# A change to a kernel

A Trainium2 kernel in raw Bass for eight cores. Each change is traced through the code before it is run; then its result is given, and at the end why.

## The inputs

From the reference program:

~~~python
D_MODEL = 2048
BATCH = 1
SEQ = 512
DEPTH = 1
D_A = D_MODEL // 2
D_B = D_MODEL // 2
A_HEADS = 8
A_EXPAND = D_A // A_HEADS
A_DV = D_A // A_HEADS
A_CHUNK = 64
B_HEADS = 16
B_KV_HEADS = 4
B_GROUP = B_HEADS // B_KV_HEADS
B_HEAD_DIM = D_B // B_HEADS
KV_DIM = B_KV_HEADS * B_HEAD_DIM
CMP_BLOCK = 32
CMP_STRIDE = 16
CMP_HIDDEN = 256
SLC_BLOCK = 64
SLC_TOP_N = 16
SLC_WEIGHTS = (1.0, 2.0, 2.0, 2.0, 1.0)
WINDOW = 512
Q_BLOCK = 128
ROPE_THETA = 500000.0
ROPE_DIM = B_HEAD_DIM // 4
D_FF = ((8 * D_MODEL // 3 + 255) // 256) * 256
EPS = 1e-6
NEG_INF = -1e30
FORCE_BONUS = 1e4
IN_SPLITS = (D_A, D_A, D_A, D_A, D_B, KV_DIM, KV_DIM, KV_DIM, KV_DIM, KV_DIM, KV_DIM, 3 * B_HEADS, D_MODEL, D_MODEL)
IN_COLS = 4 * D_A + D_B + 6 * KV_DIM + 3 * B_HEADS + 2 * D_MODEL
kernel_name = "hgrn2_nsa_parallel_hybrid_block"
_drawn_inputs = setup_inputs
def setup_inputs(seed: int = 0) -> dict:
    key = jax.random.key(seed)
    ks = jax.random.split(key, 32)
    L = DEPTH
    def nrm(k, shape, scale):
        return jax.random.normal(k, shape, jnp.float32) * scale
    def gain(k, shape):
        return 1.0 + 0.1 * jax.random.normal(k, shape, jnp.float32)
    flat = CMP_BLOCK * B_HEAD_DIM
    return {
        "x": nrm(ks[0], (BATCH, SEQ, D_MODEL), 1.0),
        "pre_mix_g": gain(ks[1], (L, D_MODEL)),
        "w_in": nrm(ks[2], (L, D_MODEL, IN_COLS), D_MODEL ** -0.5),
        "lb_table": nrm(ks[3], (L + 1, D_A), 0.5),
        "a_norm_g": gain(ks[4], (L, D_A)),
        "cmp_pe_k": nrm(ks[5], (L, CMP_BLOCK, B_HEAD_DIM), 0.1),
        "cmp_w1_k": nrm(ks[6], (L, flat, CMP_HIDDEN), flat ** -0.5),
        "cmp_b1_k": nrm(ks[7], (L, CMP_HIDDEN), 0.01),
        "cmp_w2_k": nrm(ks[8], (L, CMP_HIDDEN, B_HEAD_DIM), CMP_HIDDEN ** -0.5),
        "cmp_b2_k": nrm(ks[9], (L, B_HEAD_DIM), 0.01),
        "cmp_pe_v": nrm(ks[10], (L, CMP_BLOCK, B_HEAD_DIM), 0.1),
        "cmp_w1_v": nrm(ks[11], (L, flat, CMP_HIDDEN), flat ** -0.5),
        "cmp_b1_v": nrm(ks[12], (L, CMP_HIDDEN), 0.01),
        "cmp_w2_v": nrm(ks[13], (L, CMP_HIDDEN, B_HEAD_DIM), CMP_HIDDEN ** -0.5),
        "cmp_b2_v": nrm(ks[14], (L, B_HEAD_DIM), 0.01),
        "w_proj_a": nrm(ks[15], (L, D_A, D_MODEL), D_A ** -0.5),
        "w_proj_b": nrm(ks[16], (L, D_B, D_MODEL), D_B ** -0.5),
        "w_out": nrm(ks[17], (L, D_MODEL, D_MODEL), D_MODEL ** -0.5),
        "post_mix_g": gain(ks[18], (L, D_MODEL)),
        "pre_ffn_g": gain(ks[19], (L, D_MODEL)),
        "w_gate": nrm(ks[20], (L, D_MODEL, D_FF), D_MODEL ** -0.5),
        "w_up": nrm(ks[21], (L, D_MODEL, D_FF), D_MODEL ** -0.5),
        "w_down": nrm(ks[22], (L, D_FF, D_MODEL), D_FF ** -0.5),
        "post_ffn_g": gain(ks[23], (L, D_MODEL)),
    }
def setup_inputs(seed=0):
    import zlib
    import numpy as np
    out = dict(_drawn_inputs(seed))
    spreads = {}
    factors = {'cmp_pe_k': 8.0, 'cmp_b1_k': 64.0, 'cmp_b2_k': 200.0, 'cmp_b1_v': 8.0, 'cmp_b2_v': 8.0}
    for name, (base, spread) in spreads.items():
        noise = np.random.default_rng([zlib.crc32(name.encode()), seed]).standard_normal(out[name].shape)
        drawn = base * np.exp(spread * noise) if base else spread * noise
        out[name] = __import__('jax').numpy.asarray(drawn.astype(out[name].dtype))
    for name, factor in factors.items():
        out[name] = (out[name] * factor).astype(out[name].dtype)
    return out
~~~

## The kernel

This version passes the check below. Parts that the changes do not touch are left out, as marked.

~~~python
from contextlib import ExitStack
import numpy as np
import concourse.bass as bass
from concourse import mybir
F32 = mybir.dt.float32
F32R = mybir.dt.float32r
BF16 = mybir.dt.bfloat16
U32 = mybir.dt.uint32
ALU = mybir.AluOpType
ACT = mybir.ActivationFunctionType
AX = mybir.AxisListType
CORES = 8
P = 128
T = 512
OWN = T // CORES
PAST = T - OWN
D = 2048
DT = D // P
FF = 5632
FT = FF // P
FB = FF // 512
NT = T // P
HEADS = 8
KV = 4
DH = 64
PAIRS = 8
NC = 32
CB = 31
LEVELS = 7
EPS = 1e-6
NEG = -1e30
KB = 1024
UNIT = 1024
SPLIT_RING = 4
LEAD = SPLIT_RING - 1
RAW_BASE = 12 - SPLIT_RING
RAW_MORE = 23
Z_AT = 129.8125
DIRECT_EVERY = 8
ROUNDS = (
# ... lines 41 to 48 left out
ROUND_NAMES = [r[0] for r in ROUNDS]
FILLERS = ["pb0", "pb1", "pb2", "pb3"]
OWN_BANK = {b: 4 - (n + 1) % 2 for n, b in enumerate(FILLERS)}
OWN_BLOCKS = [b for r in ROUNDS for b in r[1] if b[:2] != "w1"] + FILLERS
LATE = ["pa0", "pa1", "pa2", "pa3"]
NEXT_X = ((2,), (3,), (4, 5), (6,), (7,))
FEATURE = ("C", "F0", "F1", "K")
def n_units(name):
    if name[:2] in ("w1", "pa", "pb"):
        return 4
    return FT // 2 if name[0] == "d" else 8
def weight_stream():
    stream, rest = [], []
# ... lines 62 to 75 left out
STREAM = weight_stream()
AT = {s: u for u, s in enumerate(STREAM)}
FIRST_LATE = AT["I1", 7] + 1
DIRECT = [u >= FIRST_LATE and (u - FIRST_LATE) % DIRECT_EVERY == 2 for u in range(len(STREAM))]
SPLIT_UNITS = [u for u in range(len(STREAM)) if not DIRECT[u]]
SPLIT_NO = {u: n for n, u in enumerate(SPLIT_UNITS)}
def turn_places():
    places = {}
    for n, b in enumerate(OWN_BLOCKS):
        end = AT[b, n_units(b) - 1]
        after = [s for s in STREAM[end + 1:] if s[0] in ROUND_NAMES]
        if b[:2] == "qb":
            places[after[1][0], after[1][1], 0] = b
        elif after:
            places[after[0][0], after[0][1], 1] = b
        else:
            places[(OWN_BLOCKS + LATE)[n + 1], 2, 0] = b
    return places
TURN_AT = turn_places()
TURN_LAG, VALUE_LAG = 2, 4
STEPS = 2 * PAIRS
LOGITS_FIRST = ("ma0", "ma1", "ma2", "ma3", "mb0", "mb1")
PARTS = ["wg", "cmp0", "cmp1", "k0", "q", "k1", "k2", "k3"]
SPLIT_AT = {("V", 4): "k0", ("V", 5): "q", ("V", 6): "k1", ("I0", 0): "k2", ("I0", 2): "k3"}
SPREAD_AT = [("o0", q, 0) for q in (4, 5, 6, 7)] + [("g3", q, 0) for q in (4, 5, 6, 7)]
LAST_SCORE, LAST_VALUE = ("I0", 7), ("I1", 1)
LAST_OWN_X = ("mb3", 7)
V_PRE, V_PREF, V_AN, V_L0, V_L1, V_B1K, V_B1V, V_N = 0, 16, 32, 40, 48, 56, 58, 60
K_ID, K_SUM, K_ROT, K_LEV, K_CM, K_C01, K_QC, K_QS, K_CC, K_SC, K_M01, K_N = (
    0, 128, 256, 384, 832, 864, 896, 904, 912, 944, 976, 980)
def step_of(name, q, s):
    if name in ("I0", "I1"):
        return 16 * int(name[1]) + 2 * q + s
    return None
def hybrid_block(nc, w, x_t, x_own, w_gate, vecs, consts, mask, rope_k, pe, w2, b2, g_post, g_postf, out):
    with ExitStack() as ctx:
        def sem(name):
            return ctx.enter_context(nc.semaphore(name))
        base = 16512
        def at(name, shape, dt, kb):
            return nc.alloc_sbuf_tensor_at(name, shape, dt, offset=base + int(kb * KB))
        slot_at = [4 * (SPLIT_RING + r) for r in range(RAW_BASE)] + [48 + 4 * r for r in range(18)] + [121, Z_AT + 44, Z_AT + 48, Z_AT + 68, Z_AT + 74]
        raw = [at(f"w_raw{r}", [P, UNIT], F32, kb) for r, kb in enumerate(slot_at)]
        low = [at(f"w_lo{r}", [P, UNIT], F32R, kb) for r, kb in enumerate(slot_at)]
        whi = [at(f"w_hi{r}", [P, UNIT], F32R, 4 * r) for r in range(SPLIT_RING)]
        XH = at("x_hi", [P, DT, T], F32R, 48)
        XL = at("x_lo", [P, DT, T], F32R, 80)
        XO = at("own_x_parts", [P, DT, P], F32R, 112)
        small_at = [120 * KB]
        def small(name, shape, dt=F32):
            size = int(np.prod(shape[1:])) * (2 if dt == BF16 else 4)
            t = nc.alloc_sbuf_tensor_at(name, shape, dt, offset=base + small_at[0])
            small_at[0] += -(-size // 32) * 32
            assert small_at[0] <= int(Z_AT * KB)
            return t
# ... lines 131 to 148 left out
        KC = small("k_cmp", [DH, KV, NC])
        VC = small("v_cmp", [NC, KV, DH])
# ... lines 151 to 162 left out
        sum_halves = con[:, K_SUM:K_SUM + OWN]
        def z(name, shape, dt, kb):
            return at(name, shape, dt, Z_AT + kb)
        XS = z("x_in", [P, DT, T], F32, 28)
        SS = z("square_sum_x", [P, T], F32, 62)
        SSO = z("square_sum_own", [P, P], F32, 64)
        RSTD = z("rstd_x", [P, T], F32, 60)
        RD = z("rstd_diagonal", [P, NT, P], F32, 66)
# ... lines 171 to 173 left out
        GL = z("gate_logits", [P, 2, 48], F32, 6)
        ob = [z(f"own_out{i}", [P, T], F32, 8 + 2 * i) for i in range(2)]
        SM = z("merge_gates", [P, 2, 4, 4, OWN], F32, 0)
        QA = z("q_a", [P, HEADS, OWN], F32, 62)
        SGA = z("silu_g", [P, HEADS, OWN], F32, 64)
        QT = z("queries", [P, 2 * PAIRS, OWN], F32, 68)
        RT = z("rope_tmp", [P, 4, 8, 8], F32, 76)
        pe2 = z("pe2", [P, 2, 16], F32, 76)
        w2s = z("w2s", [P, 2, 2, DH], F32, 76.5)
        KD = [z("cmp_in_k", [P, KV, T + 2], F32, 28), z("cmp_in_v", [P, KV, T + 2], F32, 36.25)]
        RF = [z("cmp_blocks_k", [P, 16, KV, CB], F32, 44.5), z("cmp_blocks_v", [P, 16, KV, CB], F32, 12)]
        RL = [z("cmp_lo_k", [P, 16, KV, CB], F32R, 44.5), z("cmp_lo_v", [P, 16, KV, CB], F32R, 12)]
        RH = [z("cmp_hi_k", [P, 16, KV, CB], F32R, 52.25), z("cmp_hi_v", [P, 16, KV, CB], F32R, 19.75)]
        CH = z("cmp_hidden_by_block", [KV * CB, 2 * P], F32, 70)
        HG = z("cmp_hidden", [P, 2, KV * CB], F32, 66)
        cmpo = [z("cmp_out_k", [DH, KV, NC], F32, 67), z("cmp_out_v", [DH, KV, NC], F32, 67.5)]
        FS = z("forget", [P, 4, T], F32, 0)
        FK = z("k_rest", [P, 2, T], F32, 28)
        FG = z("decay_rest", [P, PAST + 1], F32, 32)
        LP = z("prefix", [P, HEADS, OWN], F32, 34)
        KF = z("k_own", [P, HEADS, OWN], F32, 36)
        LX = z("suffix", [P, HEADS, OWN], F32, 38)
        QD = z("q_decayed", [P, 2, T // 2], F32, 40)
        KX = z("k_decayed", [P, 2, T], F32, 28)
        EQ = z("decay_q", [P, T // 2], F32, 32)
        EK = z("decay_k", [P, T // 2], F32, 33)
        EB = z("decay_all", [P, HEADS, OWN], F32, 42)
        KDT = z("k_rest_by_token", [P, HEADS, NT, P], F32, 12)
        ATT = z("att", [P, HEADS, OWN], F32, 72)
        IT = z("in_by_token", [P, 2, NT, T], F32, 28)
        ST = z("state", [P, HEADS, P], F32, 52)
        OSQ = z("o_sq", [P, T], F32, 60)
        OD = z("o_rstd_diagonal", [P, 4, P], F32, 18)
        OAF = z("oa", [P, HEADS, OWN], F32, 16)
        OAS = z("oa_parts", [P, HEADS, P], F32R, 52)
        kcs = z("rope_k", [P, 2, T], F32, 52)
        Kb = z("keys", [P, KV, T], F32, 44)
        QH = [z("q_hi_first", [P, PAIRS, OWN], F32R, 76), z("q_hi_second", [P, PAIRS, OWN], F32R, 6)]
        QL = z("q_lo", [P, 2 * PAIRS, OWN], F32R, 68)
        KH = z("keys_hi", [P, T], F32R, 4)
        KS = [z("keys_hi_over_lo", [P, KV, T], F32R, 28), z("keys_lo_over_hi", [P, KV, T], F32R, 44)]
        Vb = z("values", [P, NT, 2, KV, DH], F32, 52)
        PB = [z(f"probs{i}", [P, T], F32, 36 + 2 * i) for i in range(3)]
        PT = [z("probs_t0", [P, NT, P], F32, 42), z("probs_t1", [P, NT, P], F32, 60)]
        PC = z("probs_cmp", [P, PAIRS, NC], F32, 40)
        PCT = z("probs_cmp_t", [NC, PAIRS, P], F32, 72)
        OBF = z("ob", [P, PAIRS, OWN], F32, 66)
        OBS = z("ob_parts", [P, PAIRS, P], F32R, 56)
        YB = z("gated_b", [P, 4, 4, OWN], F32, 12)
        MF = z("merged", [P, 2, 4, OWN], F32, 16)
        MS = z("merged_parts", [P, DT, P], F32R, 20)
        XR = z("x_own", [OWN, D], F32, 28)
        GP = z("g_post", [OWN, D], F32, 36)
        H = z("h", [OWN, D], F32, 56)
        GPF = z("g_postf", [OWN, D], F32, 0)
        XF = z("h_parts", [P, DT, P], F32R, 64)
        HGF = z("h_gained", [P, 2, 4, OWN], F32, 28)
        HS = z("hidden_parts", [P, FT, P], F32R, 12)
        og = [ob[0], ob[1]]
        ou = [z(f"up_out{i}", [P, T], F32, 36 + 2 * i) for i in range(2)]
        SL = z("silu", [P, 2, 4 * OWN], F32, 40)
        HF = z("hidden", [P, 2, 4 * OWN], F32, 42)
        junk = z("junk", [OWN, T], F32, 54)
        Y = z("y", [OWN, D], F32, 36)
        ps = ctx.enter_context(nc.psum_tensor("ps", [P, 8, T], F32))
        x_in = [sem(f"x_in{i}") for i in range(8)]
        landed = [sem(f"unit_landed{r}") for r in range(RAW_BASE)] + x_in
# ... lines 241 to 243 left out
        hi_ready, lo_ready, unit_done, bank_done = sem("hi_ready"), sem("lo_ready"), sem("unit_done"), sem("bank_done")
# ... lines 245 to 274 left out
                             "hg_ready", "h_hi_ready", "h_lo_ready", "rh_half", "rh_ready"))
        gate_out, up_out, gate_turned, up_turned, silu_done, hid_ready, hid_hi, hid_lo = (sem(n) for n in (
            "gate_out", "up_out", "gate_turned", "up_turned", "silu_done", "hid_ready", "hid_hi_ready", "hid_lo_ready"))
        d_out, d_summed, d_sq, d_gained, y_ready, stored = (sem(n) for n in (
            "d_out", "d_summed", "d_sq", "d_gained", "y_ready", "stored"))
        block = ctx.enter_context(nc.Block())
        slot_of, before, use_of = [], [], []
        last, uses = {}, {}
        ring = list(range(RAW_BASE))
        freed = {AT["I1", q]: [RAW_BASE + q, RAW_BASE + 8 + q] for q in range(8)}
        for reader, slots in ((LAST_OWN_X, (16, 17)), (LAST_SCORE, (18, 19, 20, 21)), (LAST_VALUE, (22,))):
            freed[AT[reader]] = [RAW_BASE + r for r in slots] + freed.get(AT[reader], [])
        freed_by = {r: reader for reader, slots in freed.items() for r in slots}
        added = 0
        for u in range(len(STREAM)):
            slots = freed.pop(u - RAW_BASE - added, [])
            ring = slots + ring
            added += len(slots)
            if u == AT["g0", 0]:
                ring.remove(RAW_BASE + 21)
            r = ring.pop(0)
            ring.append(r)
            slot_of.append(r)
            before.append(last.get(r))
            uses[r] = uses.get(r, 1 if RAW_BASE <= r < RAW_BASE + 10 else 0) + 1
            use_of.append(uses[r])
            last[r] = u
        def wait_split(engine, u):
            engine.wait_ge(lo_ready, SPLIT_NO[u] + 1)
        def col(v, k):
            return vec[:, v + k:v + k + 1]
        def flat(t):
            return t.rearrange("p a b -> p (a b)")
        def halves(t, wid):
            v = flat(t[:]).rearrange("p (b h w) -> p b h w", h=2, w=wid)
            return v[:, :, 0, :], v[:, :, 1, :]
        def by_block(t, wid):
            return t.rearrange("p (b w) -> p b w", w=wid)
        def tiles8(t):
            return t.rearrange("p (a b) -> p a b", a=8)
        def tiles4(t):
            return t.rearrange("p (a b) -> p a b", a=4)
        @block.sync
        def _(sp):
            def load(u):
                r = slot_of[u]
                if before[u] is not None:
                    sp.wait_ge(unit_done, before[u] + 1)
                elif r >= RAW_BASE:
                    sp.wait_ge(unit_done, freed_by[r] + 1)
                sp.dma_start(raw[r][:], w[u]).then_inc(landed[r], 16)
            sp.dma_start(vec[:], vecs).then_inc(vec_in, 16)
            for u, (name, q) in enumerate(STREAM):
                if u < 8:
                    sp.dma_start(XS[:, 2 * u:2 * u + 2, :], x_t[2 * u:2 * u + 2].rearrange("k p t -> p k t")).then_inc(x_in[u], 16)
                load(u)
                if u == 8:
                    sp.dma_start(con[:], consts).then_inc(con_in, 16)
                    sp.dma_start(wgf[:], w_gate).then_inc(wg_in, 16)
                if (name, q) == ("C", 7):
                    sp.dma_start(mask_in[:], mask).then_inc(mask_in_s, 16)
            for c in range(4):
                sp.wait_ge(y_ready, c + 1)
                sp.dma_start(out[:, c * T:(c + 1) * T], Y[:, c * T:(c + 1) * T]).then_inc(stored, 16)
            sp.wait_ge(stored, 64)
        @block.gpsimd
        def _(pool):
            pool.dma_start(pe2[:], pe).then_inc(cmp_in, 16)
            pool.dma_start(w2s[:], w2).then_inc(cmp_in, 16)
            pool.dma_start(b2s[:], b2).then_inc(cmp_in, 16)
            def add_squares(g):
                if g <= 2:
                    pool.tensor_tensor(XS[:, 2 * g:2 * g + 2, :], XS[:, 2 * g:2 * g + 2, :], XS[:, 2 * g:2 * g + 2, :], ALU.mult)
                    pool.drain()
                else:
                    pool.wait_ge(sq_done, g - 2)
                if not g:
                    return
                o = pool.tensor_tensor(XS[:, 0:2, :], XS[:, 0:2, :], XS[:, 2 * g:2 * g + 2, :], ALU.add)
                if g == 3:
                    o.then_inc(half_summed, 1)
                else:
                    pool.drain()
            for g in range(8):
                k = slice(2 * g, 2 * g + 2)
                pool.wait_ge(x_lo, 2 * g + 2)
                pool.tensor_copy(XO[:, k, 0:OWN], XH[:, k, PAST:T])
                pool.tensor_copy(XO[:, k, OWN:P], XL[:, k, PAST:T]).then_inc(xo_ready, 1)
                if g <= 2:
                    add_squares(g)
                if g == 4:
                    add_squares(3)
            pool.wait_ge(kd_ready, 8)
            for x in range(2):
                pool.dma_start(KD[x][DH:P, 0::2, 0:T], KD[x][0:DH, 0::2, 1:T + 1]).then_inc(kd_in, 16)
                pool.dma_start(KD[x][0:DH, 1::2, 1:T + 1], KD[x][DH:P, 1::2, 0:T]).then_inc(kd_in, 16)
            pool.wait_ge(unit_done, AT["w1v", 3] + 1)
            pool.dma_start(kcs[:], rope_k).then_inc(kcs_in, 16)
            for kv in range(KV):
                lo, hi = Kb[:, kv, :].bitcast(F32R), KH
                pool.wait_ge(parts_lo, PARTS.index(f"k{kv}") + 1)
                pool.wait_ge(qe_ready, 1)
                pool.dma_start(KS[0][0:DH, kv, :], hi[0:DH]).then_inc(ks_ready, 16)
                pool.dma_start(KS[0][DH:P, kv, :], lo[0:DH]).then_inc(ks_ready, 16)
                pool.wait_ge(ks_ready, 64 * kv + 32)
                pool.dma_start(KS[1][0:DH, kv, :], lo[DH:P]).then_inc(ks_ready, 16)
                pool.wait_ge(ks_ready, 64 * kv + 48)
                pool.dma_start(KS[1][DH:P, kv, :], hi[DH:P]).then_inc(ks_ready, 16)
                pool.wait_ge(ks_ready, 64 * kv + 64)
            pool.wait_ge(ro_done, 1)
            pool.dma_start(XR[:], x_own).then_inc(gp_in, 16)
            pool.dma_start(GP[0:1], g_post).then_inc(gp_in, 16)
            pool.wait_ge(late_taken, 4)
            pool.dma_start(GPF[0:1], g_postf).then_inc(gpf_in, 16)
        @block.tensor
        def _(pe_):
            def mm(o, l, r, start, stop):
                return nc.tensor.matmul(o, l, r, start=start, stop=stop, skip_group_check=True)
            def keep_warm(bank, n):
                for _ in range(n):
                    mm(ps[:, bank, 0:P], ones[:], ones[:], True, True)
            turns = [0]
            def turn_slot():
                pe_.wait_ge(turn_taken, turns[0])
                turns[0] += 1
# ... lines 400 to 425 left out
            def turn_probs(k):
                turn_slot()
                pe_.wait_ge(p_ready, k + 1)
                for c in range(NT):
                    o = nc.tensor.transpose(ps[:, 5, c * P:(c + 1) * P], PB[k % 3][:, c * P:(c + 1) * P], ident)
                o.then_inc(turn_done, 1)
# ... lines 432 to 466 left out
            def states(half):
                pe_.wait_ge(it_ready, half + 1)
                for h in range(4 * half, 4 * half + 4):
                    for c in range(NT):
                        o = mm(ps[:, 6 + half, (h % 4) * P:(h % 4 + 1) * P], KDT[:, h, c, :],
                               IT[:, half, c, (h % 4) * P:(h % 4 + 1) * P], c == 0, c == NT - 1)
                o.then_inc(st_done, 1)
            def turn_kd(h):
                pe_.wait_ge(kd_done, h + 1)
                if h:
                    pe_.wait_ge(kdt_ready, h)
                else:
                    pe_.wait_ge(kc_ready, 1)
                for c in range(NT):
                    o = nc.tensor.transpose(ps[:, 6, c * P:(c + 1) * P], FK[:, h % 2, c * P:(c + 1) * P], ident)
                o.then_inc(kdt_done, 1)
            def turn_hidden(x):
                pe_.wait_ge(hidden_out, x + 1)
                for m in range(2):
                    o = nc.tensor.transpose(ps[:, 6 + x, (2 + m) * P:(2 + m) * P + KV * CB], CH[:, m * P:(m + 1) * P],
                                            ident[0:KV * CB, 0:KV * CB])
                o.then_inc(hidden_turned, 1)
            def compress_out(x):
                pe_.wait_ge(gelu_done, x + 1)
                pe_.wait_ge(cmp_in, 48)
                for m in range(2):
                    o = mm(ps[0:DH, 6 + x, 0:KV * CB], w2s[:, x, m, :], HG[:, m, :], m == 0, m == 1)
                o.then_inc(w2_done, 1)
# ... lines 495 to 633 left out
            def turn_late(n):
                pe_.wait_ge(late_out, n + 1)
                if n == 1:
                    pe_.wait_ge(own_taken, len(OWN_BLOCKS))
                if n >= 2:
                    pe_.wait_ge(late_taken, n - 1)
                for c in range(4):
                    o = mm(ps[:, 2 + n % 2, c * OWN:(c + 1) * OWN], ob[n % 2][:, c * P:(c + 1) * P], sum_halves, True, True)
                o.then_inc(late_turned, 1)
            def spread_gain(n):
                if n < 4:
                    pe_.wait_ge(late_out, 4)
                    pe_.wait_ge(gp_in, 32)
                else:
                    pe_.wait_ge(h_lo, 4)
                    pe_.wait_ge(gpf_in, 16)
                if n % 4 >= 2:
                    pe_.wait_ge(gain_ready, n - 1)
                row, cols = (GP, GPF)[n // 4], slice(n % 4 * T, (n % 4 + 1) * T)
                mm(ps[0:OWN, n // 4 * 2 + n % 2, :], ones[0:1, 0:OWN], row[0:1, cols], True, True).then_inc(gain_spread, 1)
            def sum_out(j):
                pe_.wait_ge(o_out, j + 1)
                if j == 0:
                    pe_.wait_ge(oa_ready, 1)
                if j >= 2:
                    pe_.wait_ge(o_sq, j - 1)
                    pe_.wait_ge(o_gained, j - 1)
                mm(ps[0:OWN, 6 + j % 2, :], sum_halves, ob[j % 2][:], True, True).then_inc(o_summed, 1)
            def turn_gate(j):
                pe_.wait_ge(gate_out, j + 1)
                if j < 2:
                    pe_.wait_ge(o_sq, 4)
                    pe_.wait_ge(o_gained, 4)
                else:
                    pe_.wait_ge(hid_ready, j - 1)
                for c in range(4):
                    o = mm(ps[:, 6 + j % 2, c * OWN:(c + 1) * OWN], og[j % 2][:, c * P:(c + 1) * P], sum_halves, True, True)
                o.then_inc(gate_turned, 1)
            def turn_up(j):
                pe_.wait_ge(up_out, j + 1)
                pe_.wait_ge(silu_done, j + 1)
                for c in range(4):
                    o = mm(ps[:, 6 + j % 2, (4 + c) * OWN:(5 + c) * OWN], ou[j % 2][:, c * P:(c + 1) * P], sum_halves, True, True)
                o.then_inc(up_turned, 1)
            def sum_down(j):
                pe_.wait_ge(d_out, j + 1)
                if j >= 2:
                    pe_.wait_ge(d_sq, j - 1)
                    pe_.wait_ge(d_gained, j - 1)
                mm(ps[0:OWN, 2 + j % 2, :], sum_halves, ob[j % 2][:], True, True).then_inc(d_summed, 1)
            def all_tokens(u, name, q):
                hi_w, lo_w = whi[SPLIT_NO[u] % SPLIT_RING], low[slot_of[u]]
                rnd = ROUND_NAMES.index(name)
                if (name, q) == ("C", 0):
                    for part, (w, x) in enumerate(((hi_w, XH), (hi_w, XL), (lo_w, XH))):
                        if part == 0:
                            pe_.wait_ge(hi_ready, 1)
                            pe_.wait_ge(x_hi, 2)
                        elif part == 1:
# ... lines 693 to 695 left out
                        for k in range(2):
                            for c in range(4):
                                done = mm(ps[:, c, :], w[:, k * T + c * P:k * T + (c + 1) * P], x[:, k, :], part + k == 0, False)
                    done.then_inc(unit_done, 1)
                    return
                for j in range(2):
# ... lines 702 to 707 left out
                    for c in range(4):
# ... lines 709 to 721 left out
                        if k == DT - 1 and c < 3:
                            done.then_inc(bank_done, 1)
                done.then_inc(unit_done, 1)
            def own_tokens(u, name, q, parts, bank, last_q):
                side(name, q, 0)
                if DIRECT[u]:
                    pe_.wait_ge(landed[slot_of[u]], 16 * use_of[u])
                else:
                    wait_split(pe_, u)
                for j in range(2):
                    ws = slice(j * T, (j + 1) * T)
                    k = 2 * q + j
                    end = q == last_q and j == 1
                    if DIRECT[u]:
                        done = mm(ps[:, bank, :], parts[:, k, :].bitcast(F32), raw[slot_of[u]][:, ws], k == 0, end)
                    else:
                        hi_w, lo_w = whi[SPLIT_NO[u] % SPLIT_RING], low[slot_of[u]]
                        mm(ps[:, bank, :], parts[:, k, :], hi_w[:, ws], k == 0, False)
                        done = mm(ps[:, bank, :], parts[:, k, :], lo_w[:, ws], False, end)
                done.then_inc(unit_done, 1)
            def hidden_cmp(u, x, q):
                hi_w, lo_w = whi[SPLIT_NO[u] % SPLIT_RING], low[slot_of[u]]
# ... lines 744 to 749 left out
                for jl in range(4):
# ... lines 751 to 755 left out
                    done = mm(o, lo, hi_w[:, ws], False, j == 15)
                done.then_inc(unit_done, 1)
            pe_.wait_ge(const_ok, 1)
            keep_warm(7, 16)
            for u, (name, q) in enumerate(STREAM):
# ... lines 761 to 785 left out
                elif name[0] == "o":
                    j = int(name[1])
                    if j == 0 and q == 0:
                        pe_.wait_ge(turn_taken, turns[0])
                        pe_.wait_ge(own_taken, len(OWN_BLOCKS))
                    if j >= 2 and q == 0:
                        pe_.wait_ge(o_out, j - 1)
# ... lines 793 to 832 left out
        def _(act):
            act_fn = nc.scalar.activation
            def load_root():
                act_fn(root_warm[:], zero[:], ACT.Sqrt)
            def split_hi(n):
                if n >= len(SPLIT_UNITS):
                    return
                u = SPLIT_UNITS[n]
                r = slot_of[u]
                if n >= SPLIT_RING:
                    act.wait_ge(unit_done, SPLIT_UNITS[n - SPLIT_RING] + 1)
                act.wait_ge(landed[r], 16 * use_of[u])
                act_fn(whi[n % SPLIT_RING][:], raw[r][:], ACT.Copy).then_inc(hi_ready, 1)
            def round_x(g):
                act.wait_ge(x_in[g], 16)
                for k in (2 * g, 2 * g + 1):
                    act_fn(XH[:, k, :], XS[:, k, :], ACT.Identity, scale=col(V_PRE, k)).then_inc(x_hi, 1)
            def square_x(g):
                act.wait_ge(x_lo, 2 * g + 2)
                v = XS[:, 2 * g:2 * g + 2, :]
                act_fn(v, v, ACT.Square).then_inc(sq_done, 1)
            turns = [0]
            def turned():
                turns[0] += 1
                act.wait_ge(turn_done, turns[0])
            def take_own(name):
                n = OWN_BLOCKS.index(name)
                act.wait_ge(unit_done, AT[name, n_units(name) - 1] + 1)
                act.wait_ge(rstd_ready, 1)
                if n >= 2:
                    act.wait_ge(turn_done, turn_no[OWN_BLOCKS[n - 2]])
                scale = {"qb": rq[:], "pb": 1.0}.get(name[:2], rt[:, NT:NT + 1])
                act_fn(ob[n % 2][:], ps[:, OWN_BANK.get(name, 4), :], ACT.Identity, scale=scale).then_inc(own_taken, 1)
            turn_no = {}
            def take_turn(name):
# ... lines 868 to 871 left out
                if name[:2] == "qa":
                    act_fn(flat(QA[:, 4 * j:4 * j + 4, :]), quarter, ACT.Copy).then_inc(turn_taken, 1)
                elif name[:2] == "pb":
                    act_fn(flat(YB[:, j]), quarter, ACT.Copy).then_inc(turn_taken, 1)
                elif name[:2] == "sg":
                    act_fn(flat(SGA[:, 4 * j:4 * j + 4, :]), quarter, ACT.Silu).then_inc(turn_taken, 1)
                elif name[:2] == "qb":
                    v = QT[:, 8 * j:8 * j + 8, :]
                    act_fn(flat(v[0:DH]), ps[0:DH, 5, :], ACT.Copy)
                    act_fn(flat(v[DH:P]), ps[0:DH, 5, :], ACT.Copy).then_inc(turn_taken, 1)
                else:
                    if name == "mb0":
                        act.wait_ge(ks_ready, 64 * KV)
                    act_fn(flat(SM[:, 0 if name[1] == "a" else 1, j]), quarter,
                           ACT.Copy if name in LOGITS_FIRST else ACT.Sigmoid).then_inc(turn_taken, 1)
            def decays(lev):
                wid = 1 << (lev - 1)
                act.wait_ge(px_ready, lev)
                act_fn(by_block(EQ[:], wid), halves(LP, wid)[1], ACT.Exp)
                act_fn(by_block(EK[:], wid), halves(LX, wid)[0], ACT.Exp).then_inc(dec_done, 1)
            def exponentiate(k):
                act.wait_ge(max_ready, k + 1)
                if k >= 2:
                    act.wait_ge(turn_done, prob_turn[k - 3])
                act_fn(PB[k % 3][:], ps[:, 6, :], ACT.Exp, bias=negmax[:, k % 4:k % 4 + 1],
                       accum_out=expsum[:, k % 4:k % 4 + 1]).then_inc(exp_done, 1)
            prob_turn = {}
            def round_queries():
                act.drain()
                for half in range(2):
                    o = act_fn(QH[half][:], QT[:, 8 * half:8 * half + 8, :], ACT.Copy)
                o.then_inc(parts_hi, 1)
            def round_keys(kv):
                act.wait_ge(k_ready, kv + 1)
                if kv:
                    act.wait_ge(ks_ready, 64 * kv)
                act_fn(KH[:], Kb[:, kv, :], ACT.Copy).then_inc(parts_hi, 1)
            def take_probs(k):
                turned()
                prob_turn[k] = turns[0]
                if k >= 2:
                    act.wait_ge(v_done, k - 1)
                act_fn(flat(PT[k % 2][:]), ps[:, 5, :], ACT.Copy).then_inc(turn_taken, 1)
            def take_hidden(x):
                act.wait_ge(unit_done, AT[("w1k", "w1v")[x], 3] + 1)
                if x:
                    act.wait_ge(hidden_turned, 1)
                act_fn(CH[:], ps[0:KV * CB, 6 + x, 0:2 * P], ACT.Copy).then_inc(hidden_out, 1)
            def gelu(x):
                act.wait_ge(hidden_turned, x + 1)
                if x:
                    act.wait_ge(w2_done, 1)
                for m in range(2):
                    o = act_fn(HG[:, m, :], ps[:, 6 + x, (2 + m) * P:(2 + m) * P + KV * CB], ACT.Gelu_apprx_tanh,
                               bias=col((V_B1K, V_B1V)[x], m))
                o.then_inc(gelu_done, 1)
            def bias_cmp(x):
                act.wait_ge(w2_done, x + 1)
                act.wait_ge(cmp_in, 48)
                act_fn(cmpo[x][:, :, 0:CB], ps[0:DH, 6 + x, 0:KV * CB].rearrange("p (a b) -> p a b", a=KV),
                       ACT.Identity, bias=b2s[:, x:x + 1]).then_inc(cmp_biased, 1)
            def norm_square(src, n, j, done, summed):
                act.wait_ge(summed, j + 1)
                act_fn(junk[:], src, ACT.Square, accum_out=ssq[:, n, j:j + 1]).then_inc(done, 1)
                act.drain()
            def norm_root(n):
                act.wait_ge(tot_ready, n + 1)
                act_fn(tot[:, n:n + 1], tot[:, n:n + 1], ACT.Sqrt, bias=eps[0:OWN, 0:1], scale=1.0 / D).then_inc(nstd_ready, 1)
            def hi_part(dst, src, ready, n, done):
                act.wait_ge(ready, n)
                act_fn(dst, src, ACT.Copy).then_inc(done, 1)
            def side(name, q):
                here = (name, q)
# ... lines 945 to 947 left out
                if here == ("C", 5):
                    act.wait_ge(wg_in, 16)
                    act_fn(wgs[:, :, 0], wgf[:], ACT.Copy).then_inc(parts_hi, 1)
                if here == ("F0", 1):
                    act.wait_ge(lb_shifted, 1)
# ... lines 953 to 961 left out
                if here == ("C", 7):
                    act.wait_ge(rrow_done, 1)
                    act_fn(RSTD[:], ps[:, 6, :], ACT.Copy).then_inc(rrow_ready, 1)
                    act.wait_ge(glog_done, 1)
                    act.wait_ge(rstd_ready, 1)
# ... lines 967 to 1038 left out
                if here in (("pb0", 0), ("pb0", 2)):
                    half = q // 2
                    act.wait_ge(st_done, half + 1)
                    act_fn(flat(ST[:, 4 * half:4 * half + 4, :]), ps[:, 6 + half, :], ACT.Copy).then_inc(st_ready, 1)
                if here == ("pb1", 1):
                    act.wait_ge(ro_done, 1)
# ... lines 1045 to 1050 left out
                if name in LATE and q == 3:
                    n = LATE.index(name)
                    act.wait_ge(unit_done, AT[name, 3] + 1)
                    act.wait_ge(turn_done, turn_no[OWN_BLOCKS[n - 2 if n < 2 else -1]])
                    if n >= 2:
                        act.wait_ge(late_turned, n - 1)
                    act_fn(ob[n % 2][:], ps[:, n % 2, :], ACT.Copy).then_inc(late_out, 1)
                if q == 3 and (name in LATE[1:] or name == "o0"):
                    j = LATE.index(name) - 1 if name != "o0" else 3
                    act.wait_ge(m_ready, j + 1)
                    act_fn(MS[:, 4 * j:4 * j + 4, 0:OWN], MF[:, j % 2], ACT.Copy).then_inc(m_hi, 1)
                if (name, q, 0) in SPREAD_AT:
                    n = SPREAD_AT.index((name, q, 0))
                    row, cols = (GP, GPF)[n // 4], slice(n % 4 * T, (n % 4 + 1) * T)
                    act.wait_ge(gain_spread, n + 1)
                    act_fn(row[:, cols], ps[0:OWN, n // 4 * 2 + n % 2, :], ACT.Copy).then_inc(gain_ready, 1)
                if name[0] == "o" and q == 2 and name != "o0":
                    j = int(name[1]) - 1
                    norm_square(ps[0:OWN, 6 + j % 2, :], 0, j, o_sq, o_summed)
                if name[0] == "o" and q == 7:
                    j = int(name[1])
                    act.wait_ge(unit_done, AT[name, 7] + 1)
                    if j < 2:
                        act.wait_ge(late_turned, 3 + j)
                    else:
                        act.wait_ge(o_summed, j - 1)
                    act_fn(ob[j % 2][:], ps[:, 4 + j % 2, :], ACT.Copy).then_inc(o_out, 1)
                if here == ("g0", 0):
                    norm_square(ps[0:OWN, 7, :], 0, 3, o_sq, o_summed)
# ... lines 1080 to 1086 left out
                if here == ("g0", 6):
                    norm_root(1)
                    act.wait_ge(rh_half, 5)
                    act_fn(rh[DH:P, :], rn[0:OWN, 1:2], ACT.Copy)
                    act_fn(rh[0:DH, :], rn[0:OWN, 1:2], ACT.Copy).then_inc(rh_ready, 1)
                if name[0] == "g" and q == 7:
                    j = int(name[1:])
                    act.wait_ge(unit_done, AT[name, 7] + 1)
                    if j < 2:
                        act.wait_ge(o_summed, 3 + j)
# ... lines 1097 to 1106 left out
                if here == ("d0", 3) or (name[0] == "g" and name != "g0" and q == 3):
                    j = int(name[1:]) - 1 if name[0] == "g" else FB - 1
                    act.wait_ge(hid_ready, j + 1)
                    act_fn(HS[:, 4 * j:4 * j + 4, 0:OWN], tiles4(HF[:, j % 2, :]), ACT.Copy).then_inc(hid_hi, 1)
                if name[0] == "d" and q == 2 and name != "d0":
                    j = int(name[1]) - 1
                    norm_square(ps[0:OWN, 2 + j % 2, :], 2, j, d_sq, d_summed)
                if name[0] == "d" and q == FT // 2 - 1:
                    j = int(name[1])
                    act.wait_ge(unit_done, AT[name, q] + 1)
                    if j < 2:
                        act.wait_ge(gate_turned, FB - 1 + (1 - j))
                        act.wait_ge(gate_turned, FB)
                    else:
                        act.wait_ge(d_summed, j - 1)
                    act_fn(ob[j % 2][:], ps[:, j % 2, :], ACT.Copy).then_inc(d_out, 1)
            act.wait_ge(const_ok, 1)
            load_root()
# ... lines 1125 to 1138 left out
        def _(dve):
            tt, ts, stt = nc.vector.tensor_tensor, nc.vector.tensor_scalar, nc.vector.scalar_tensor_tensor
            MUL, ADD, SUB, MAX = ALU.mult, ALU.add, ALU.subtract, ALU.max
            def then():
                dve.drain()
            def split_lo(n):
                if n >= len(SPLIT_UNITS):
                    return
                r, p = slot_of[SPLIT_UNITS[n]], n % SPLIT_RING
                dve.wait_ge(hi_ready, n + 1)
                tt(low[r][:], raw[r][:], whi[p][:].bitcast(F32), SUB).then_inc(lo_ready, 1)
            def rest_x(g):
                for k in (2 * g, 2 * g + 1):
                    dve.wait_ge(x_hi, k + 1)
                    stt(XL[:, k, :], XS[:, k, :], col(V_PRE, k), XH[:, k, :].bitcast(F32), MUL, SUB).then_inc(x_lo, 1)
            def lo_part(dst, src, hi, ready, n, done):
                dve.wait_ge(ready, n)
                tt(dst, src, hi.bitcast(F32), SUB).then_inc(done, 1)
            def wait_bank(name, c):
                if c < 3:
                    dve.wait_ge(bank_done, 3 * ROUND_NAMES.index(name) + c + 1)
                else:
                    dve.wait_ge(unit_done, AT[name, 7] + 1)
            def take_cmp():
                dve.wait_ge(rrow_ready, 1)
                for c in range(4):
                    wait_bank("C", c)
                    x, pair = c // 2, c % 2
                    tt(KD[x][0:DH, 2 * pair, 1:T + 1], ps[0:DH, c, :], RSTD[0:DH], MUL).then_inc(kd_ready, 1)
                    tt(KD[x][DH:P, 2 * pair + 1, 0:T], ps[DH:P, c, :], RSTD[DH:P], MUL).then_inc(kd_ready, 1)
                    dve.wait_ge(kd_ready, 2 * c + 2)
                    dve.sem_inc(pre_taken, 1)
            def blocks(x):
                dve.wait_ge(kd_in, 64)
                dve.wait_ge(cmp_in, 48)
                for kv in range(KV):
                    for jh in range(2):
                        src = KD[x][:, kv, 1 + 16 * jh:1 + 16 * jh + 16 * CB].rearrange("p (n s) -> p s n", s=16)[:, 0:16:2, :]
                        o = tt(RF[x][:, 8 * jh:8 * jh + 8, kv, :], src,
                               pe2[:, x, 8 * jh:8 * jh + 8].unsqueeze(2).to_broadcast([P, 8, CB]), ADD)
                o.then_inc(blocks_ready, 1)
            def take_forget(half):
                for i in range(4):
                    wait_bank(f"F{half}", i)
                    tt(FS[:, i, :], ps[:, i, :], RSTD[:], MUL).then_inc(f_taken, 1)
                    dve.wait_ge(f_taken, 4 * half + i + 1)
                    dve.sem_inc(pre_taken, 1)
# ... lines 1186 to 1241 left out
            def maxima(k):
                dve.wait_ge(s_done, k + 1)
                nc.vector.tensor_reduce(negmax[:, k % 4:k % 4 + 1], ps[:, 6, :], AX.X, MAX, negate=True).then_inc(max_ready, 1)
            def weigh(k):
                hp, b = k // 2, k % 2
                r = slice(k % 4, k % 4 + 1)
                dve.wait_ge(exp_done, k + 1)
                dve.reciprocal(rsum[:, r], expsum[:, r])
                then()
                tt(rsum[:, r], rsum[:, r], gates[:, hp, 1 + b:2 + b], MUL)
                then()
                ts(PB[k % 3][:], PB[k % 3][:], rsum[:, r], None, MUL).then_inc(p_ready, 1)
            def take_in(half):
                if half:
                    dve.wait_ge(v_done, STEPS)
                for c in range(NT):
                    wait_bank(f"I{half}", c)
                    o = ts(IT[:, half, c, :], ps[:, c, :], rtm[:, c:c + 1], None, MUL)
                    o.then_inc(pre_taken, 1)
                dve.wait_ge(pre_taken, 24 + 4 * half)
                dve.sem_inc(it_ready, 1)
            def side(name, q):
# ... lines 1264 to 1486 left out
                if name[0] == "u" and q == 7:
                    j = int(name[1:])
                    dve.wait_ge(unit_done, AT[name, 7] + 1)
                    dve.wait_ge(rh_ready, 1)
                    if j >= 2:
                        dve.wait_ge(up_turned, j - 1)
                    ts(ou[j % 2][:], ps[:, 4 * (j % 2) + 1, :], rh[:], None, MUL).then_inc(up_out, 1)
                if q == 2 and (here == ("d0", 2) or (name[0] == "g" and name != "g0")):
                    j = int(name[1:]) - 1 if name[0] == "g" else FB - 1
# ... lines 1496 to 1506 left out
            def gain_out(j):
                dve.wait_ge(o_sq, j + 1)
                dve.wait_ge(gain_ready, j + 1)
                tt(H[:, j * T:(j + 1) * T], ps[0:OWN, 6 + j % 2, :], GP[:, j * T:(j + 1) * T], MUL).then_inc(o_gained, 1)
            def gain_down(j):
                dve.wait_ge(d_sq, j + 1)
                dve.wait_ge(gain_ready, 4 + j + 1)
                tt(Y[:, j * T:(j + 1) * T], ps[0:OWN, 2 + j % 2, :], GPF[:, j * T:(j + 1) * T], MUL).then_inc(d_gained, 1)
# ... lines 1515 to 1537 left out
def by_tile(v):
    return v.reshape(-1, P).T
def rope_tables(pos):
    half = 8
    inv = np.float32(500000.0) ** (-np.arange(half, dtype=np.float32) * np.float32(2.0) / np.float32(16))
    ang = np.asarray(pos).astype(np.float32)[:, None] * inv[None, :]
    return np.cos(ang), np.sin(ang)
def rope_rows(pos):
    cos, sin = rope_tables(pos)
    c, s = np.ones((DH, len(pos)), np.float32), np.zeros((DH, len(pos)), np.float32)
    for r in (0, 8):
        c[r:r + 8], s[r:r + 8] = cos.T, sin.T
    return c, s
def core_constants(core):
# ... lines 1552 to 1566 left out
    t = np.tile(own, 2)[:, None]
# ... lines 1568 to 1571 left out
    cos, sin = rope_tables(np.tile(own, 2))
# ... lines 1573 to 1577 left out
    rope = np.stack([np.tile(rc, (2, 1)), np.tile(rs, (2, 1))], axis=1)
    return k, mask, np.ascontiguousarray(rope)
def kernel(**inputs):
# ... lines 1581 to 1593 left out
    stream = np.empty((len(STREAM), P, UNIT), np.float32)
    for u, (name, q) in enumerate(STREAM):
        if name in ("w1k", "w1v"):
            piece = a["cmp_w1_" + name[2]][0].reshape(4, 4, P, 2 * P)[q]
            stream[u] = piece.transpose(1, 0, 2).reshape(P, UNIT)
        else:
            stream[u] = wide[name][2 * P * q:2 * P * (q + 1)].reshape(2, P, 512).transpose(1, 0, 2).reshape(P, UNIT)
    x = a["x"][0]
    shared = {
        "w_gate": np.ascontiguousarray(w_in[:, 6656:6704].reshape(DT, P, 48).transpose(1, 0, 2)),
        "vecs": np.ascontiguousarray(np.concatenate([by_tile(v) for v in (
            a["pre_mix_g"][0], a["pre_ffn_g"][0], a["a_norm_g"][0], a["lb_table"][0], a["lb_table"][1],
            a["cmp_b1_k"][0], a["cmp_b1_v"][0])], axis=1)),
        "pe": np.ascontiguousarray(np.stack([a["cmp_pe_" + v][0].reshape(16, P).T for v in "kv"], axis=1)),
# ... lines 1608 to 1626 left out
    args = [nc.dram_tensor("in_" + n, v.shape, mybir.dt.from_np(v.dtype), kind="ExternalInput").ap()
            for n, v in arrays.items()]
    res = nc.dram_tensor("out", [OWN, D], F32, kind="ExternalOutput").ap()
# ... lines 1630 to 1633 left out
~~~

## The check

Each version is built for the chip and then run in the instruction-level simulator with its race detector on. The run must end, and the outputs must be finite and agree with the reference within bounds. A version can fail by a data race, a semaphore race, a deadlock, NaN or inf, wrong values, a read of memory that it has not written, or a refusal by the build. The simulator fills memory that was never written with NaN and refuses most reads of bytes that still belong to an earlier tile.

## Change 1, to the kernel above

~~~diff
--- before.py
+++ after.py
@@ -103,6 +103,40 @@
 V_PRE, V_PREF, V_AN, V_L0, V_L1, V_B1K, V_B1V, V_N = 0, 16, 32, 40, 48, 56, 58, 60
 K_ID, K_SUM, K_ROT, K_LEV, K_CM, K_C01, K_QC, K_QS, K_CC, K_SC, K_M01, K_N = (
     0, 128, 256, 384, 832, 864, 896, 904, 912, 944, 976, 980)
+SLOT_AT = ([4 * (SPLIT_RING + r) for r in range(RAW_BASE)] + [48 + 4 * r for r in range(18)]
+           + [121, Z_AT + 44, Z_AT + 48, Z_AT + 68, Z_AT + 74])
+def plan_slots():
+    slot_of, before, use_of, lands = [], [], [], []
+    last, uses = {}, {}
+    ring = list(range(RAW_BASE))
+    freed = {AT["I1", q]: [RAW_BASE + q - 1, RAW_BASE + q, RAW_BASE + 8 + q - 1, RAW_BASE + 8 + q] for q in (1, 3, 5, 7)}
+    for reader, slots in ((LAST_OWN_X, (16, 17)), (LAST_SCORE, (18, 19, 20, 21)), (LAST_VALUE, (22,))):
+        freed[AT[reader]] = [RAW_BASE + r for r in slots] + freed.get(AT[reader], [])
+    freed_by = {r: reader for reader, slots in freed.items() for r in slots}
+    added = 0
+    for u in range(len(STREAM)):
+        slots = freed.pop(u - RAW_BASE - added, [])
+        ring = slots + ring
+        added += len(slots)
+        if u == AT["g0", 0]:
+            ring.remove(RAW_BASE + 21)
+        r = ring.pop(0)
+        ring.append(r)
+        slot_of.append(r)
+        before.append(last.get(r))
+        first = u - 1
+        if first >= FIRST_LATE and lands[first] == slot_of[first] and r == slot_of[first] + 1 and SLOT_AT[r] == SLOT_AT[r - 1] + 4:
+            lands.append(lands[u - 1])
+            use_of.append(use_of[u - 1])
+        else:
+            uses[r] = uses.get(r, 1 if RAW_BASE <= r < RAW_BASE + 10 else 0) + 1
+            lands.append(r)
+            use_of.append(uses[r])
+        last[r] = u
+    return slot_of, before, use_of, lands, freed_by
+SLOT_OF, BEFORE, USE_OF, LANDS, FREED_BY = plan_slots()
+def is_pair(u):
+    return u + 1 < len(STREAM) and LANDS[u] == SLOT_OF[u] and LANDS[u + 1] == SLOT_OF[u] != SLOT_OF[u + 1]
 def step_of(name, q, s):
     if name in ("I0", "I1"):
         return 16 * int(name[1]) + 2 * q + s
@@ -114,9 +148,10 @@
         base = 16512
         def at(name, shape, dt, kb):
             return nc.alloc_sbuf_tensor_at(name, shape, dt, offset=base + int(kb * KB))
-        slot_at = [4 * (SPLIT_RING + r) for r in range(RAW_BASE)] + [48 + 4 * r for r in range(18)] + [121, Z_AT + 44, Z_AT + 48, Z_AT + 68, Z_AT + 74]
-        raw = [at(f"w_raw{r}", [P, UNIT], F32, kb) for r, kb in enumerate(slot_at)]
-        low = [at(f"w_lo{r}", [P, UNIT], F32R, kb) for r, kb in enumerate(slot_at)]
+        slot_of, before, use_of, lands, freed_by = SLOT_OF, BEFORE, USE_OF, LANDS, FREED_BY
+        raw = [at(f"w_raw{r}", [P, UNIT], F32, kb) for r, kb in enumerate(SLOT_AT)]
+        raw_pair = {r: at(f"w_raw_pair{r}", [P, 2 * UNIT], F32, kb) for r, kb in enumerate(SLOT_AT[:-1]) if SLOT_AT[r + 1] == kb + 4}
+        low = [at(f"w_lo{r}", [P, UNIT], F32R, kb) for r, kb in enumerate(SLOT_AT)]
         whi = [at(f"w_hi{r}", [P, UNIT], F32R, 4 * r) for r in range(SPLIT_RING)]
         XH = at("x_hi", [P, DT, T], F32R, 48)
         XL = at("x_lo", [P, DT, T], F32R, 80)
@@ -278,27 +313,6 @@
         d_out, d_summed, d_sq, d_gained, y_ready, stored = (sem(n) for n in (
             "d_out", "d_summed", "d_sq", "d_gained", "y_ready", "stored"))
         block = ctx.enter_context(nc.Block())
-        slot_of, before, use_of = [], [], []
-        last, uses = {}, {}
-        ring = list(range(RAW_BASE))
-        freed = {AT["I1", q]: [RAW_BASE + q, RAW_BASE + 8 + q] for q in range(8)}
-        for reader, slots in ((LAST_OWN_X, (16, 17)), (LAST_SCORE, (18, 19, 20, 21)), (LAST_VALUE, (22,))):
-            freed[AT[reader]] = [RAW_BASE + r for r in slots] + freed.get(AT[reader], [])
-        freed_by = {r: reader for reader, slots in freed.items() for r in slots}
-        added = 0
-        for u in range(len(STREAM)):
-            slots = freed.pop(u - RAW_BASE - added, [])
-            ring = slots + ring
-            added += len(slots)
-            if u == AT["g0", 0]:
-                ring.remove(RAW_BASE + 21)
-            r = ring.pop(0)
-            ring.append(r)
-            slot_of.append(r)
-            before.append(last.get(r))
-            uses[r] = uses.get(r, 1 if RAW_BASE <= r < RAW_BASE + 10 else 0) + 1
-            use_of.append(uses[r])
-            last[r] = u
         def wait_split(engine, u):
             engine.wait_ge(lo_ready, SPLIT_NO[u] + 1)
         def col(v, k):
@@ -316,13 +330,22 @@
             return t.rearrange("p (a b) -> p a b", a=4)
         @block.sync
         def _(sp):
+            def wait_free(u):
+                if before[u] is not None:
+                    sp.wait_ge(unit_done, before[u] + 1)
+                elif slot_of[u] >= RAW_BASE:
+                    sp.wait_ge(unit_done, freed_by[slot_of[u]] + 1)
             def load(u):
                 r = slot_of[u]
-                if before[u] is not None:
-                    sp.wait_ge(unit_done, before[u] + 1)
-                elif r >= RAW_BASE:
-                    sp.wait_ge(unit_done, freed_by[r] + 1)
-                sp.dma_start(raw[r][:], w[u]).then_inc(landed[r], 16)
+                if u and lands[u] != r:
+                    return
+                wait_free(u)
+                if is_pair(u):
+                    wait_free(u + 1)
+                    both = w[u:u + 2].rearrange("u p f -> (u p f)").rearrange("(p f) -> p f", p=P)
+                    sp.dma_start(raw_pair[r][:], both).then_inc(landed[r], 16)
+                else:
+                    sp.dma_start(raw[r][:], w[u]).then_inc(landed[r], 16)
             sp.dma_start(vec[:], vecs).then_inc(vec_in, 16)
             for u, (name, q) in enumerate(STREAM):
                 if u < 8:
@@ -725,7 +748,7 @@
             def own_tokens(u, name, q, parts, bank, last_q):
                 side(name, q, 0)
                 if DIRECT[u]:
-                    pe_.wait_ge(landed[slot_of[u]], 16 * use_of[u])
+                    pe_.wait_ge(landed[lands[u]], 16 * use_of[u])
                 else:
                     wait_split(pe_, u)
                 for j in range(2):
@@ -838,10 +861,10 @@
                 if n >= len(SPLIT_UNITS):
                     return
                 u = SPLIT_UNITS[n]
-                r = slot_of[u]
+                r, land = slot_of[u], lands[u]
                 if n >= SPLIT_RING:
                     act.wait_ge(unit_done, SPLIT_UNITS[n - SPLIT_RING] + 1)
-                act.wait_ge(landed[r], 16 * use_of[u])
+                act.wait_ge(landed[land], 16 * use_of[u])
                 act_fn(whi[n % SPLIT_RING][:], raw[r][:], ACT.Copy).then_inc(hi_ready, 1)
             def round_x(g):
                 act.wait_ge(x_in[g], 16)
@@ -1598,6 +1621,10 @@
             stream[u] = piece.transpose(1, 0, 2).reshape(P, UNIT)
         else:
             stream[u] = wide[name][2 * P * q:2 * P * (q + 1)].reshape(2, P, 512).transpose(1, 0, 2).reshape(P, UNIT)
+    for u in range(len(STREAM)):
+        if is_pair(u):
+            both = np.concatenate([stream[u], stream[u + 1]], axis=1)
+            stream[u:u + 2] = both.reshape(2, P, UNIT)
     x = a["x"][0]
     shared = {
         "w_gate": np.ascontiguousarray(w_in[:, 6656:6704].reshape(DT, P, 48).transpose(1, 0, 2)),
~~~

### Trace

1. The hunks, in order.
 - `SLOT_AT` and `plan_slots()` move to module level. The `I1` releases go from one per q to groups of four slots at odd q. New list `lands`, new helper `is_pair`.
 - `raw_pair[r]`: [P, 2048] F32 tensors over adjacent slots r and r+1.
 - The old planner inside the kernel is removed.
 - `load` on sync: `wait_free`, one DMA for two units, a return for the second unit.
 - `own_tokens` and `split_hi` wait on `landed[lands[u]]`.
 - Host: the two units of a pair are interleaved row by row in `stream`.

2. Constants. SPLIT_RING = 4, RAW_BASE = 8. `SLOT_AT` has 8 + 18 + 5 = 31 entries: slots 0..7 at 16..44 KB, 8..25 at 48..116, slot 26 at 121, 27 and 28 at Z+44 and Z+48, 29 at Z+68, 30 at Z+74. Adjacent neighbours are 0..25 in a chain (44+4 = 48 included), and 27 with 28 (173.8125 + 4 = 177.8125, exact in floating point). `raw_pair` exists under the same test `SLOT_AT[r + 1] == kb + 4` that the planner uses, so every pair has its tensor. The largest in the chain, r = 24, covers 112..120 KB and stays inside its two slots. The names used by `plan_slots` (`AT`, `FIRST_LATE`, `LAST_*`, `Z_AT`) are all defined above it.

3. Are slots released too early by the new grouping? The x parts hold two 2 KB tiles per slot, so slot 8+q is XH tiles 2q, 2q+1, and slot 16+q is the same of XL. For q = 1 the list is [8, 9, 16, 17], all with `freed_by` = ("I1", 1), which reads tiles 2 and 3 after ("I1", 0) read 0 and 1. For q = 7: [14, 15, 22, 23]. Every slot is released at its old reader or one `I1` unit later. Slots 24..30 keep their readers; slot 30 is put in front of q = 1's list. `unit_done` is incremented by matmuls, and the Trainium skill states that these complete in program order, so the count proves the earlier unit finished.

4. Is any release key skipped? `freed.pop(u - RAW_BASE - added, [])` sees a key that rises by one per u and drops when `added` grows. It retraces keys already popped, then continues upward, so no key is jumped. The exact contents of `weight_stream` are left out, but this holds for any order with enough stream after `I1`. Slot 29 enters through ("I0", 7), well before `ring.remove(RAW_BASE + 21)`.

5. The pair rule by hand. Assume `I1` is contiguous in the stream and the six slots 24..29 are already in, so the ring holds 14. Key ("I1", 1) fires at u = I1,1 + 14: slots 30, 8, 9, 16, 17 go to five consecutive units. Slot 30 is single. Slot 9 = 8 + 1 and `lands[first] == slot_of[first]`, so (8, 9) pairs; 16 is not 10; (16, 17) pairs. A third unit cannot join, because `lands` of a second unit differs from its slot.

6. Counts. The second unit copies `use_of` and does not raise `uses[r+1]`; the single DMA increments `landed[r]` by 16 once. So `16 * use_of[u]` equals the increments of that semaphore, both for the first slot and for a later load into slot r+1 on its own semaphore. Slots 8..17 still start at 1; the first eight are visibly `x_in`, whose one DMA each gives 16. The semaphores of 16 and 17 come from lines left out, but their counting rule is unaltered.

7. Can an old wait on `landed[r]` overlap the next increment? The danger is slot r reloaded alone after unit u, while the split of u+1 still waits for the old count. After a pair both slots are appended next to each other. On the next trip r and r+1 pop together, and the greedy rule either pairs them again, whose load calls `wait_free(u)` and `wait_free(u + 1)`, or pairs r with r-1, which uses semaphore r-1. An insertion could separate them.

8. The insertions, continuing step 5's arithmetic: they fire at about I1,1 + 14, + 21, + 27, + 33, the last at I1,7 + 27. Ring slots popped between them were last used 19 or more units earlier, before `FIRST_LATE`, and so were never paired. After that only slot 29 is removed, which is adjacent to nothing. If `weight_stream` spaced it differently, unit u would already have landed before its `unit_done`, so the full 16n is present and the value test could not be met by partial later increments. No misread of data follows either way.

9. Overwrite of the second slot. The pair DMA writes 8 KB per partition over r and r+1. `last[r] = u` is set for every unit, paired or not, so `before[u + 1]` names the last reader of r+1. `wait_free(u + 1)` runs in the sync program ahead of the DMA. ScalarE's read of `raw` and VectorE's write of `low` precede PE's read through `hi_ready` and `lo_ready`, hence precede `unit_done`.

10. Does the extra wait stall the queue for ever? Load u now needs `before[u + 1]`. With a ring of at least 8 that is at most u - 7, and with 14 it is u - 13. ScalarE's lead is 3 split units, about 4 with a direct unit between. Landing for u + 4 (pair reaching u + 5) then needs unit u - 3 at the worst, already behind PE. No cycle appears. `before[u + 1]` is never u, since the two slots differ.

11. Data layout. Host: `concatenate(axis=1)` gives [128, 2048], reshaped into two stream rows; flat order is partition p's 1024 values of u, then of u+1. Device: `w[u:u + 2]` is contiguous, flattened and split as (p f) with p = 128, so f = 2048. Left half lands in slot r, right half in r+1. `raw[r + 1]` reads at its own address, 4 KB further. Concatenate copies, so the assignment into `stream` does not alias. Pairs are disjoint. The DMA has 128 partitions and equal shapes; one semaphore reaching 16 covers both halves, as the Trainium skill says that the full 16 means that all data landed.

12. Slot 29 against `XF` (Z+64..72). Slot assignment changed, so the last unit on 29 may move nearer `g0`. `XF` comes from the normalised output, which needs `o_out` of the last `o` block, issued after `unit_done` of ("o3", 7). Every earlier unit is done by then, and 29 is out of the ring from ("g0", 0).

13. Other readers of `landed`: the printed ones are `split_hi` and the direct path of `own_tokens`, both changed. Left-out parts of `all_tokens` and `hidden_cmp` are units at or before `I1`, which are never paired.

14. Weighing. No fault was found. The riskiest access is the pair DMA's write into slot r+1, and `wait_free(u + 1)` closes it; the shared landing count is closed by the copied `use_of`. Residual risk lies in the unseen stream order and in how strictly the semaphore checker treats two waiters of one count. The forecast is a pass.

Verdict before the run: it passes the check (chance of passing: 86 in 100).

### Result

The version read memory that it had not written, or went out of bounds.

~~~text
RuntimeError: Attempt to read data for sbuf tensor w_raw27_76 (id: 33) accessed memory that's potentially conflicting with
  - w_raw_pair27_105 (line 150, 
~~~

## Trying a fix

The message, cut after "line 150,", refuses a read through `w_raw27_76`, tensor `raw[27]`, because its bytes conflict with `w_raw_pair27_105`, tensor `raw_pair[27]`; line 150 belongs to the pair tensor and is the `return` of `at`. Slots 27 and 28 are adjacent, at Z_AT + 44 and Z_AT + 48, so `load` fills both by one DMA through `raw_pair[27]`. Those bytes then belong to that tensor, yet `split_hi`, `split_lo` and the direct path of `own_tokens` still read `raw[slot_of[u]]`. The changed `dma_start` set this off; step 11 checked only the address. A repair has to read each unit through the tensor that its DMA wrote, in all three readers. Writing through two `raw` tensors would need two DMAs and undo the pairing.

~~~diff
--- before.py
+++ after.py
@@ -314,4 +314,10 @@
             "d_out", "d_summed", "d_sq", "d_gained", "y_ready", "stored"))
         block = ctx.enter_context(nc.Block())
+        def raw_of(u):
+            if is_pair(u):
+                return raw_pair[lands[u]][:, 0:UNIT]
+            if lands[u] != slot_of[u]:
+                return raw_pair[lands[u]][:, UNIT:2 * UNIT]
+            return raw[slot_of[u]][:]
         def wait_split(engine, u):
             engine.wait_ge(lo_ready, SPLIT_NO[u] + 1)
@@ -757,5 +763,5 @@
                     end = q == last_q and j == 1
                     if DIRECT[u]:
-                        done = mm(ps[:, bank, :], parts[:, k, :].bitcast(F32), raw[slot_of[u]][:, ws], k == 0, end)
+                        done = mm(ps[:, bank, :], parts[:, k, :].bitcast(F32), raw_of(u)[:, ws], k == 0, end)
                     else:
                         hi_w, lo_w = whi[SPLIT_NO[u] % SPLIT_RING], low[slot_of[u]]
@@ -862,9 +868,9 @@
                     return
                 u = SPLIT_UNITS[n]
-                r, land = slot_of[u], lands[u]
+                land = lands[u]
                 if n >= SPLIT_RING:
                     act.wait_ge(unit_done, SPLIT_UNITS[n - SPLIT_RING] + 1)
                 act.wait_ge(landed[land], 16 * use_of[u])
-                act_fn(whi[n % SPLIT_RING][:], raw[r][:], ACT.Copy).then_inc(hi_ready, 1)
+                act_fn(whi[n % SPLIT_RING][:], raw_of(u), ACT.Copy).then_inc(hi_ready, 1)
             def round_x(g):
                 act.wait_ge(x_in[g], 16)
@@ -1170,5 +1176,5 @@
                 r, p = slot_of[SPLIT_UNITS[n]], n % SPLIT_RING
                 dve.wait_ge(hi_ready, n + 1)
-                tt(low[r][:], raw[r][:], whi[p][:].bitcast(F32), SUB).then_inc(lo_ready, 1)
+                tt(low[r][:], raw_of(SPLIT_UNITS[n]), whi[p][:].bitcast(F32), SUB).then_inc(lo_ready, 1)
             def rest_x(g):
                 for k in (2 * g, 2 * g + 1):
~~~

Each printed reader now names the tensor that its DMA wrote, with the same addresses, counts and space. The new risk is that `low[r]` takes over half of a pair before the other half is read through `raw_pair`; the passing kernel does the like when slot 8 overwrites part of `XH` while later tiles are still read. A left-out reader of `raw`, or a race in the shared landing that the refusal hid, remains possible but less likely. Chance of passing: 84 in 100.

The patched version passed the check.

The run confirms that each reader may take a pair's bytes through a half of `raw_pair`, with the halves of split units overwritten through `low`; it does not test the three reader hunks one by one, and the patched version was not run on a chip. The instructions, addresses, waits and counts are as in the failing version, so the patch only quiets the check. It keeps the pairing and gives up no overlap.

## Why change 1 failed

The rule, taken from the message and the stated check, is that the simulator refuses most reads through one allocated tensor of bytes last written through another. Before the change, `load` wrote every unit through `raw[r]`, and `split_hi`, `split_lo` and the direct path of `own_tokens` read it under that same name.

On a chip the addresses coincide and the reads wait for the full landing count, so only the checker objects (not run).

The trace in hindsight. Step 11 stopped short: "`raw[r + 1]` reads at its own address, 4 KB further." That sentence, and "Left half lands in slot r" before it, are true of the addresses, but the step never asked under which tensor the bytes had been written. Step 2 had already noted that each pair has its own `raw_pair` tensor, and step 9 followed the pair DMA's write, yet neither compared that name with the reader's. The check's own sentence, that the simulator refuses most reads of bytes that still belong to an earlier tile, together with the separate `at(f"w_raw_pair{r}", ...)` and the unchanged `raw[r][:]` reads, gave the warning before the run. Step 14 repeated the miss: it called the write into slot r+1 closed by `wait_free(u + 1)` and placed the remaining risk in the stream order and the semaphore checker, and the fault was in neither.

Step 8's count of the insertions follows from step 5's assumptions about the stream. The patched version keeps the same waits and passed, so no fault lay there.

To carry over. When a change adds a second allocated tensor over bytes of existing ones, compare the name each write uses with the name each later read uses; matching addresses and correct waits do not satisfy a simulator that tracks which tensor owns the bytes.
